# A change to a kernel

A Trainium2 kernel in raw Bass. Each change is traced through the code before it is run; then its result is given, and at the end why.

## The inputs

From the reference program:

~~~python
D_MODEL = 1024
BATCH = 1
SEQ = 2048
DEPTH = 1
ATTN_HEADS = 8
ATTN_KV_HEADS = 2
ATTN_HEAD_DIM = 64
Q_PER_KV = ATTN_HEADS // ATTN_KV_HEADS
WINDOW = 128
ATTN_BLOCK = WINDOW
ATTN_WIDTH = ATTN_HEADS * ATTN_HEAD_DIM
KV_WIDTH = ATTN_KV_HEADS * ATTN_HEAD_DIM
HGRN_HEADS = 4
HGRN_KEY_DIM = 128
HGRN_VAL_DIM = 128
HGRN_WIDTH = HGRN_HEADS * HGRN_VAL_DIM
HGRN_KEY_WIDTH = HGRN_HEADS * HGRN_KEY_DIM
HGRN_CHUNK = 32
MIX_WIDTH = ATTN_WIDTH + HGRN_WIDTH
IN_SPLITS = [ATTN_WIDTH, KV_WIDTH, KV_WIDTH, HGRN_KEY_WIDTH, HGRN_KEY_WIDTH, HGRN_WIDTH, HGRN_WIDTH]
IN_WIDTH = sum(IN_SPLITS)
N_GROUPS = 4
EXPERTS_PER_GROUP = 8
N_EXPERTS = N_GROUPS * EXPERTS_PER_GROUP
TOP_K = 2
EXPERT_FF = D_MODEL // 4
NORM_EPS = 1e-6
NEG_INF = -1e30
CHUNK = 64
N_LEFT_CHUNKS = 8
BAND = (N_LEFT_CHUNKS + 1) * CHUNK
A_HEADS = 8
A_HEAD_DIM = 64
A_WIDTH = A_HEADS * A_HEAD_DIM
REL_CLIP = 256
B_HEADS = 8
B_HEAD_DIM = 64
B_WIDTH = B_HEADS * B_HEAD_DIM
IDX_HEADS = 8
IDX_DIM = 32
def setup_inputs(seed=0):
    out = dict(first_inputs(seed))
    for name, value in second_inputs(seed + 1).items():
        if name != "x":
            out[name + "_2"] = value
    return out
def setup_inputs(seed=0):
    import zlib
    import numpy as np
    out = dict(_drawn_inputs(seed))
    spreads = {}
    factors = {'ln1_pre': 4.233,
     'ln1_post': 4.482,
     'ln2_post': 8.0,
     'attn_sinks': 3.5,
     'attn_out_norm': 5.726,
     'hgrn_lb': 8.0,
     'hgrn_out_norm': 7.426,
     'b_router_group': 8.0,
     'b_router_expert': 5.827,
     'norm_gain_2': 5.774,
     'b_merge_2': 8.0,
     'rel_bias_2': 8.0}
    for name, (base, spread) in spreads.items():
        noise = np.random.default_rng([zlib.crc32(name.encode()), seed]).standard_normal(out[name].shape)
        drawn = base * np.exp(spread * noise) if base else spread * noise
        out[name] = __import__('jax').numpy.asarray(drawn.astype(out[name].dtype))
    for name, factor in factors.items():
        out[name] = (out[name] * factor).astype(out[name].dtype)
    return out
~~~

## The kernel

This version passes the check below. Parts that the changes do not touch are left out, as marked.

~~~python
import math
from contextlib import ExitStack, contextmanager
import numpy as np
import concourse.bass as bass
from concourse import mybir
F32 = mybir.dt.float32
F32R = mybir.dt.float32r
I32 = mybir.dt.int32
U32 = mybir.dt.uint32
ALU = mybir.AluOpType
ACT = mybir.ActivationFunctionType
AX = mybir.AxisListType
P = 128
T = 2048
D = 1024
KD = D // P
NB = T // P
EPS = 1e-6
NEG = -1e30
GONE = -3e38
AH, AKV, HD = 8, 2, 64
# ... lines 22 to 29 left out
CW, LEFT = 64, 8
BAND = LEFT * CW + P
CLIP = 256
# ... lines 33 to 39 left out
C_ID, C_TRI, C_AFTER, C_BEFORE, C_ONES, C_CHUNK = range(6)
# ... lines 41 to 76 left out
    def sem(name):
        held.append(nc.alloc_semaphore(f"{stage}_{name}"))
        return held[-1]
# ... lines 80 to 88 left out
def settle(g, eng):
    eng.sem_inc(g.tick, 1)
def head(v, out, x):
    return v.tensor_copy(out.bitcast(F32R), x)
def rest(v, out, x, top):
    return v.tensor_tensor(out.bitcast(F32R), x, top, ALU.subtract)
def one_pass(nc, out, lhsT, rhs, **where):
    return nc.tensor.matmul(out, lhsT.bitcast(F32R), rhs.bitcast(F32R), **where)
# ... lines 97 to 100 left out
        sb = lambda n, s, d=F32: x.enter_context(nc.sbuf_tensor(n, s, d))
        sem = x.enter_context(semaphores(nc, "modulation"))
# ... lines 103 to 113 left out
        small, wload, sig, cact, mm, used, diags, grows = map(
            sem, "small_loaded ada_w_loaded c_sigmoid c_silu mod_product mod_added diag_ready gate_rows".split())
# ... lines 116 to 185 left out
def stage_project1(nc, g):
    with ExitStack() as x:
        sb = lambda n, s, d=F32: x.enter_context(nc.sbuf_tensor(n, s, d))
        sem = x.enter_context(semaphores(nc, "project1"))
# ... lines 190 to 204 left out
        pg = x.enter_context(nc.psum_tensor("p1_pg", [P, 6, 512], F32))
# ... lines 206 to 215 left out
                def load(i, u, uses, last):
                    sp.wait_ge(x_free, i + 1)
                    sp.dma_start(xb[:, u, :], g.x[0, bass.ds(i * P, P), :]).then_inc(x_loaded[u], 16)
# ... lines 219 to 277 left out
                def turn(i, u):
                    pe.wait_ge(xn_ready, i + 1)
                    pe.wait_ge(hT_ready, i + 1)
                    for k in range(KD):
                        last = nc.tensor.transpose(pt[:, k // 4, (k % 4) * P:(k % 4 + 1) * P], xn[:, k * P:(k + 1) * P], g.square[:, C_ID, :])
                    last.then_inc(t_done, 1)
# ... lines 284 to 359 left out
def overlapped(eng, n, step, ring=2):
# ... lines 361 to 375 left out
def stage_mix(nc, g):
    with ExitStack() as x:
        sb = lambda n, s, d=F32: x.enter_context(nc.sbuf_tensor(n, s, d))
        sem = x.enter_context(semaphores(nc, "mix"))
# ... lines 380 to 391 left out
        S = sb("m_scores", [P, 2, 2 * P])
        Pb = sb("m_probs", [P, 2, 2 * P])
        PT = sb("m_probsT", [P, 2, 2 * P])
# ... lines 395 to 400 left out
        at = sb("m_att", [P, AW])
# ... lines 402 to 410 left out
        bank = [x.enter_context(nc.psum_tensor(f"m_bank{b}", [P, 512], F32)) for b in range(8)]
        B0, B1, BS0, BS1, BPT, BO, X0, W0 = bank
        MX, NM, L, ES, RL, SSA, MSA, RSA, SSH, MSH, RSH, SST, MST, RST, SSX, RSX = range(16)
# ... lines 414 to 418 left out
        loaded, x_loaded = ([sem(f"{n}_{u}") for u in range(2)] for n in ("block_loaded", "x_loaded"))
# ... lines 420 to 430 left out
                def load(i, u, uses, last):
                    sp.wait_ge(s["front_free"], i + 1)
                    sp.dma_start(qT[0:HD, u, :, :], g.qaT.rearrange("(h d) t -> d h t", d=HD)[:, :, bass.ds(i * P, P)]).then_inc(loaded[u], 16)
                    sp.dma_start(kT[0:HD, u, :, :], g.kaT.rearrange("(h d) t -> d h t", d=HD)[:, :, bass.ds(i * P, 2 * P)]).then_inc(loaded[u], 16)
                    for n in range(AKV):
                        sp.dma_start(kT[HD:HD + 1, u, n, :], g.c_padflag[:, bass.ds(i * P + LEFT * CW - P, 2 * P)]).then_inc(loaded[u], 16)
                    sp.dma_start(vw[:, u, :, :], g.va[bass.ds(i * P, 2 * P), :].rearrange("(c p) n -> p c n", p=P)).then_inc(loaded[u], 16)
                    sp.dma_start(hx[:, u, :, :], g.hg5[bass.ds(i * P, P), :, :]).then_inc(loaded[u], 16)
                    sp.wait_ge(s["loads_free"], i + 1)
                    sp.dma_start(xb[:, u, :], g.x[0, bass.ds(i * P, P), :]).then_inc(x_loaded[u], 16)
# ... lines 441 to 601 left out
                act.sem_inc(s["pt_read"], 1)
                act.sem_inc(s["p_ready"], 2)
# ... lines 604 to 657 left out
                v.sem_inc(s["loads_free"], 2)
# ... lines 659 to 664 left out
                v.sem_inc(s["s_read"], 2)
                v.sem_inc(s["tp_done"], 2)
                v.sem_inc(s["pv_done"], 2)
                v.wait_ge(s["w_loaded"], 16 * 9)
                v.wait_ge(s["neg_ready"], 3)
                def rowmax(i, u, h):
                    v.wait_ge(s["qk_done"], AH * i + h + 1)
                    v.wait_ge(s["p_ready"], AH * i + h + 1)
                    settle(g, v)
                    nc.vector.tensor_tensor_reduce(S[:, h % 2, :], (BS0, BS1)[h % 2][:, 0:2 * P], alibi[:, h, :], 1.0, sinks[:, h:h + 1],
                                                   ALU.add, ALU.max, sm[:, MX, h:h + 1]).then_inc(s["s_read"], 1)
                    v.drain()
                    nc.vector.tensor_scalar(sm[:, NM, h:h + 1], sm[:, MX, h:h + 1], -1.0, None, ALU.mult).then_inc(s["nm_ready"], 1)
# ... lines 678 to 726 left out
                            v.sem_inc(s["loads_free"], 1)
# ... lines 728 to 769 left out
def stage_route(nc, g):
    with ExitStack() as x:
        sb = lambda n, s, d=F32: x.enter_context(nc.sbuf_tensor(n, s, d))
        sem = x.enter_context(semaphores(nc, "route"))
# ... lines 774 to 781 left out
        mx = sb("r_max", [P, 2, NB])
        first = sb("r_first", [P, NB])
# ... lines 784 to 791 left out
        pt = x.enter_context(nc.psum_tensor("r_total", [P, NB, NE], F32))
# ... lines 793 to 918 left out
def stage_experts(nc, g):
# ... lines 920 to 924 left out
    with ExitStack() as x:
        sb = lambda n, s, d=F32: x.enter_context(nc.sbuf_tensor(n, s, d))
        sem = x.enter_context(semaphores(nc, "experts"))
# ... lines 928 to 937 left out
        px = x.enter_context(nc.psum_tensor("e_px", [P, 2, 512], F32))
        ph = x.enter_context(nc.psum_tensor("e_ph", [P, 2, 512], F32))
        pa = x.enter_context(nc.psum_tensor("e_pa", [P, 512], F32))
        py = x.enter_context(nc.psum_tensor("e_py", [P, 2, 512], F32))
# ... lines 942 to 944 left out
        w_loaded, gathered, stored = ([sem(f"{n}_{u}") for u in range(RING)] for n in ("tile_w_loaded", "gathered", "tile_stored"))
# ... lines 946 to 948 left out
                def load(i, u, uses):
                    e = sp.value_load(g.tile_expert[0:1, bass.ds(i, 1)], min_val=0, max_val=NE - 1)
                    sp.wait_ge(s["w_free"], i + 1)
                    for n, w in enumerate((g.w_exp_gate, g.w_exp_up)):
                        sp.dma_start(wgu[:, u, :, n * FF:(n + 1) * FF], w[0, bass.ds(e, 1)].rearrange("o (k p) f -> p (o k) f", p=P)).then_inc(w_loaded[u], 16)
                    sp.dma_start(wd[:, u, :, :], g.w_exp_down[0, bass.ds(e, 1)].rearrange("o (k p) n -> p (o k) n", p=P)).then_inc(w_loaded[u], 16)
# ... lines 955 to 1055 left out
def stage_combine(nc, g):
    NW = BH * HD + 2 * HD + IH * ID + ID + IH
    CB = BH * HD + 2 * HD
    with ExitStack() as x:
        sb = lambda n, s, d=F32: x.enter_context(nc.sbuf_tensor(n, s, d))
        sem = x.enter_context(semaphores(nc, "combine"))
# ... lines 1062 to 1078 left out
        px = x.enter_context(nc.psum_tensor("b_px", [P, 2, 512], F32))
# ... lines 1080 to 1084 left out
        loaded, gathered, stored_f, stored_t = ([sem(f"{n}_{u}") for u in range(2)] for n in ("block_loaded", "block_gathered", "front_stored", "tail_stored"))
# ... lines 1086 to 1092 left out
                def load(i, u, uses, last):
                    sp.wait_ge(s["gather_free"], i + 1)
                    sp.dma_start(xb[:, u, :], g.x1[bass.ds(i * P, P), :]).then_inc(loaded[u], 16)
                    sp.dma_start(rope[:, u, :], g.c_rope[bass.ds(i * P, P), :]).then_inc(loaded[u], 16)
# ... lines 1097 to 1239 left out
def growing(eng, unit, body):
    for q in range(GROUPS):
        start = 4 * unit * (q * (q + 1) // 2)
        with eng.Fori(0, 2) as j:
            for u in range(2):
                body(4 * q + 2 * j + u, u, 2 * q + j + 1, start + (2 * j + u) * (unit * (q + 1)), q)
def stage_index_scores(nc, g):
    with ExitStack() as x:
        sb = lambda n, s, d=F32: x.enter_context(nc.sbuf_tensor(n, s, d))
        sem = x.enter_context(semaphores(nc, "index_scores"))
# ... lines 1250 to 1258 left out
        k_loaded, parts, dot, relu, acc, freed, sc_free = map(sem, "ik_loaded parts_ready dots_done relu_done accumulated loads_free score_free".split())
        loaded, stored = ([sem(f"{n}_{u}") for u in range(2)] for n in ("iq_loaded", "score_stored"))
        with nc.Block() as block:
# ... lines 1262 to 1266 left out
                def load(i, u, uses, at, q):
                    sp.wait_ge(freed, i + 1)
                    for n in range(4):
                        sp.dma_start(iq[n * ID:(n + 1) * ID, u, :, :], g.iqT.rearrange("(h d) t -> d h t", d=ID)[:, :, bass.ds(i * P, P)]).then_inc(loaded[u], 16)
                    sp.dma_start(iw[:, u, :], g.iw[bass.ds(i * P, P), :]).then_inc(loaded[u], 16)
                    sp.dma_start(caus[:, u, :], g.c_causal[bass.ds(i - 4 * q, 1), :, :].rearrange("o p n -> p (o n)")).then_inc(loaded[u], 16)
# ... lines 1273 to 1278 left out
                def body(i, u, uses, at, q):
                    pe.wait_ge(parts, i + 2)
                    for h in range(IH):
                        for c in range(q + 1):
                            n = h * (q + 1) + c
                            pe.wait_ge(relu, at + n + 1)
                            one_pass(nc, pl[n % 8][:, :], qs[:, u, h, :], ks[:, c * 512:(c + 1) * 512], start=True, stop=True).then_inc(dot, 1)
# ... lines 1286 to 1288 left out
                def body(i, u, uses, at, q):
                    for n in range(IH * (q + 1)):
                        act.wait_ge(dot, at + n + 1)
                        act.wait_ge(acc, at + n + 1)
                        nc.scalar.activation(rel[:, n % 4, :], pl[n % 8][:, :], ACT.Relu).then_inc(relu, 1)
                growing(act, IH, body)
            @block.vector
            def _(v):
# ... lines 1297 to 1307 left out
                def body(i, u, uses, at, q):
# ... lines 1309 to 1314 left out
                    for h in range(IH):
                        for c in range(q + 1):
                            cols = sc[:, u, c * 512:(c + 1) * 512]
# ... lines 1318 to 1329 left out
            def _(pool):
                def body(i, u, uses, at, q):
                    pool.wait_ge(freed, i + 3)
                    settle(g, pool)
                    n = 512 * (q + 1)
                    pool.dma_start(g.score[bass.ds(i * P, P), 0:n], sc[:, u, 0:n]).then_inc(stored[u], 16)
                    pool.wait_ge(stored[u], 16 * uses)
                    pool.sem_inc(sc_free, 1)
                growing(pool, IH, body)
def stage_select(nc, g):
    with ExitStack() as x:
        sb = lambda n, s, d=F32: x.enter_context(nc.sbuf_tensor(n, s, d))
        sem = x.enter_context(semaphores(nc, "select"))
# ... lines 1343 to 1355 left out
        bank = [x.enter_context(nc.psum_tensor(f"s_bank{n}", [P, 512], F32)) for n in range(8)]
        w1_loaded, w2_loaded, done, read, pen_ready, pen_stored, zeroed, zero_stored = map(
            sem, "w1_loaded w2_loaded group_done group_read penalty_ready penalty_stored zeroed zero_stored".split())
        sc_loaded, xT_loaded, stored = ([sem(f"{n}_{u}") for u in range(2)] for n in ("score_loaded", "xT_loaded", "stored"))
        wi = g.w_in_2[0].rearrange("(k p) n -> p k n", p=P)
        with nc.Block() as block:
            @block.sync
            def _(sp):
                sp.dma_start(bm[:], g.b_merge_2[0].rearrange("a (k p) -> p (a k)", p=P), allow_slow_non_contiguous=True).then_inc(w1_loaded, 16)
                def load(before, groups):
                    def body(i, u, uses, last):
                        sp.wait_ge(done, 10 + before + groups * (i - 1))
                        sp.dma_start(xT[:, u, :, :], g.xn3T.rearrange("(k p) t -> p k t", p=P)[:, :, bass.ds(i * P, P)]).then_inc(xT_loaded[u], 16)
                    return body
# ... lines 1370 to 1374 left out
            def _(pe):
# ... lines 1376 to 1379 left out
                def body(i, u, uses, last):
                    pe.wait_ge(xT_loaded[u], 16 * uses)
                    for q in range(5):
                        pe.wait_ge(read, 5 * i + q + 1)
                        b = bank[q]
                        for c in range(4) if q != 2 else (None,):
                            for k in range(KD):
                                if c is not None:
                                    at = q * 512 + c * P
# ... lines 1389 to 1395 left out
                def body2(i, u, uses, last):
                    pe.wait_ge(xT_loaded[u], 16 * uses + 16 * NB // 2)
                    for q in range(4):
                        pe.wait_ge(read, 5 * NB + 4 * i + q + 2)
                        for c in range(4):
                            for k in range(KD):
                                at = (q * 4 + c) * P
# ... lines 1403 to 1406 left out
            def _(act):
# ... lines 1408 to 1414 left out
                def body(i, u, uses, last):
# ... lines 1416 to 1423 left out
                    act.dma_start(g.va2[bass.ds(i * P + LEFT * CW, P), :], out[:, u, 1024:1536]).then_inc(stored[u], 16)
                    act.dma_start(g.sgaT.rearrange("(c p) t -> p c t", p=P)[:, :, bass.ds(i * P, P)], cut(3)).then_inc(stored[u], 16)
                    act.dma_start(g.sgbT.rearrange("(c p) t -> p c t", p=P)[:, :, bass.ds(i * P, P)], cut(4)).then_inc(stored[u], 16)
                pairs(act, NB, body)
                def body2(i, u, uses, last):
                    act.wait_ge(stored[u], 80 * (NB // 2 + 1) + 16 * (uses - 1))
                    for q in range(4):
                        act.wait_ge(done, 10 + 5 * NB + 4 * i + q + 1)
                        for c in range(4):
                            n = 4 * q + c
                            mm = nc.scalar.activation(out[:, u, n * P:(n + 1) * P], bank[q][:, c * P:(c + 1) * P], ACT.Sigmoid, bias=bm[:, n:n + 1])
# ... lines 1435 to 1441 left out
            def _(pool):
                def load(q):
                    n = 512 * (q + 1)
                    pool.dma_start(score[q % 2][:, :, 0:n], g.score[q * 512:(q + 1) * 512, 0:n].rearrange("(b p) n -> p b n", p=P)).then_inc(sc_loaded[q % 2], 16)
                load(0)
                load(1)
                for q in range(GROUPS):
                    n = 512 * (q + 1)
                    for b in range(4):
                        pool.wait_ge(pen_ready, 4 * q + b + 1)
                        pool.dma_start(g.pen[(4 * q + b) * P:(4 * q + b + 1) * P, 0:n], score[q % 2][:, b, 0:n]).then_inc(pen_stored, 16)
                    pool.wait_ge(pen_stored, 64 * (q + 1))
                    if q + 2 < GROUPS:
                        load(q + 2)
            @block.vector
            def _(v):
                V = nc.vector
                V.memset(out[:, 0, :], 0.0).then_inc(zeroed, 1)
                for q in range(GROUPS):
# ... lines 1461 to 1463 left out
                    def count_from(at_least, op=ALU.is_ge):
                        for b in range(4):
                            unread = work[:, b // 2, :].bitcast(mybir.dt.bfloat16)[:, b % 2 * T:b % 2 * T + n]
                            V.tensor_scalar(unread, s[:, b, 0:n], at_least(b), None, op, ALU.add, accum_out=count[:, b:b + 1])
# ... lines 1468 to 1472 left out
                    with v.Fori(0, 31):
# ... lines 1474 to 1481 left out
                    V.tensor_scalar(floor[:], least[:].bitcast(F32), 0.9 * NEG, None, ALU.max)
                    count_from(lambda b: least[:, b:b + 1].bitcast(F32), ALU.is_gt)
                    for b in range(4):
# ... lines 1485 to 1487 left out
                        V.tensor_tensor_scan(rank[:, 0:n], tie[:, 0:n], tie[:, 0:n], count[:, b:b + 1], ALU.add, ALU.bypass)
                        v.drain()
                        V.scalar_tensor_tensor(out=rank[:, 0:n], in0=rank[:, 0:n], scalar=float(TOPK), in1=tie[:, 0:n], op0=ALU.is_gt, op1=ALU.mult)
                        v.drain()
                        V.scalar_tensor_tensor(out=row, in0=row, scalar=floor[:, b:b + 1], in1=rank[:, 0:n], op0=ALU.is_lt, op1=ALU.max)
                        v.drain()
                        V.tensor_scalar(row, row, NEG, None, ALU.mult).then_inc(pen_ready, 1)
# ... lines 1495 to 1652 stand in the diff
                    act.wait_ge(ext_stored, 16)
                    every_query = bass.AP(tensor=g.rel_ext.tensor, offset=0, ap=[[0, P], [BAND + P, NH], [1, BAND + P]])
                    act.dma_start(g.rel_rows[:, :, :], every_query).then_inc(rows_stored, 16)
# ... lines 1656 to 1740 stand in the diff
        sem = x.enter_context(semaphores(nc, "output"))
        wab, wo = g.w_branches, g.w_last
        fg = sb("o_gain", [P, D])
        y = sb("o_y", [P, 2, 2, 4, P])
        gz = sb("o_gates", [P, 2, 2 * KD, P])
        xb = sb("o_x", [P, 2, D])
        mer = sb("o_merged", [P, 2, 2, KD, P])
# ... lines 1748 to 1751 left out
        pb = [x.enter_context(nc.psum_tensor(f"o_branch{n}", [P, 512], F32)) for n in range(4)]
        po = [x.enter_context(nc.psum_tensor(f"o_out{n}", [P, 512], F32)) for n in range(2)]
        w_loaded, half_ready, br, br_read, merged, out_done, out_read, res, ssq, msq, rs, freed, front_free = map(
            sem, "w_loaded half_ready branch_done branch_read merged out_done out_read residual sum_squares mean_square rs_ready loads_free front_free".split())
        loaded, x_loaded, stored = ([sem(f"{n}_{u}") for u in range(2)] for n in ("loaded", "x_loaded", "stored"))
        with nc.Block() as block:
            @block.sync
            def _(sp):
                sp.dma_start(fg[:], g.final_norm_gain_2.rearrange("(o n) -> o n", o=1).to_broadcast([P, D])).then_inc(w_loaded, 16)
                def load(i, u, uses, last):
                    sp.wait_ge(front_free, i + 1)
                    cols = bass.ds(i * P, P)
                    for n, src in enumerate((g.yaT, g.ybT)):
                        sp.dma_start(y[:, u, n, :, :], src.rearrange("(k p) t -> p k t", p=P)[:, :, cols]).then_inc(loaded[u], 16)
                    sp.dma_start(gz[:, u, :, :], g.gzT.rearrange("(k p) t -> p k t", p=P)[:, :, cols]).then_inc(loaded[u], 16)
                    sp.wait_ge(freed, i + 1)
                    sp.dma_start(xb[:, u, :], g.x2[cols, :]).then_inc(x_loaded[u], 16)
                pairs(sp, NB, load)
# ... lines 1770 to 1784 left out
            def _(pe):
# ... lines 1786 to 1788 left out
                def branches(i, u, uses):
                    pe.wait_ge(loaded[u], 48 * uses)
                    for n in range(2):
                        for m in range(2):
                            pe.wait_ge(br_read, 4 * i + 2 * n + m + 1)
                            for c in range(4):
                                for k in range(4):
                                    at = (4 * m + c) * P
                                    mm = nc.tensor.matmul(pb[2 * n + m][:, c * P:(c + 1) * P], wab[:, n, k, at:at + P], y[:, u, n, k, :], start=(k == 0), stop=(k == 3))
# ... lines 1798 to 1858 left out
_SCRATCH = dict(qaT=(AW, T), kaT=(KVW, P + T), va=(P + T, KVW), hg5=(T, 5, HW_), x1=(T, D), xn2=(T, D), ids=((NT * P, 1), I32), ys=(NT * P, D), x2=(T, D), xn3T=(D, T), qbT=(BH * HD, T), kbT=(HD, T),
                iqT=(IH * ID, T), ikT=(ID, T), vb=(T, HD), iw=(T, IH), score=(T, T), pen=(T, T),
                qa2T=(512, T), ka2T=(512, LEFT * CW + T), va2=(LEFT * CW + T, 512), sgaT=(512, T), sgbT=(512, T), gzT=(2 * D, T), rel_ext=(8, BAND + P), rel_rows=(P, 8, BAND + P), yaT=(512, T), ybT=(512, T))
def build(nc, g):
    with ExitStack() as x:
        sb = lambda n, s, d=F32: x.enter_context(nc.sbuf_tensor(n, s, d))
        g.square = sb("square", [P, 6, P])
        g.scale = sb("norm_scale", [P, 2, KD])
        g.shift = sb("norm_shift", [P, 2, KD])
        g.gate = sb("gate_rows", [P, 2, D])
# ... lines 1869 to 1910 left out
~~~

## The check

Each version is built for the chip and then run in the instruction-level simulator with its race detector on. The run must end, and the outputs must be finite and agree with the reference within bounds. A version can fail by a data race, a semaphore race, a deadlock, NaN or inf, wrong values, a read of memory that it has not written, or a refusal by the build. The simulator fills memory that was never written with NaN and refuses most reads of bytes that still belong to an earlier tile.

## Change 1, to the kernel above

~~~diff
--- before.py
+++ after.py
@@ -1495,158 +1495,176 @@
 def stage_attend(nc, g, banded):
     name = "banded" if banded else "sparse"
     NH = 8
+    PAIRS = NH // 2
     KW = BAND if banded else T
-    KT = LEFT * CW + T if banded else T
-    CUTS = 4 if banded else 2
-    PIECE = KT // CUTS
+    TILES = [min(BAND // P, i + 1) if banded else i + 1 for i in range(NB)]
+    WIDTHS = [[512] * (n // 4) + [P * (n % 4)] * (n % 4 > 0) for n in TILES]
+    first = [0]
+    for widths in WIDTHS:
+        first.append(first[-1] + NH * len(widths))
+    STEPS = [(i, p) for i in range(NB) for p in range(PAIRS)]
+    KH = NH if banded else 1
+    PIECE = 512
+    SB, TB, PB = 3, 3, 4
+    def piece(i, h, c):
+        return first[i] + h * len(WIDTHS[i]) + c
+    def turned(i, p, c, m):
+        return first[i] + 2 * (p * len(WIDTHS[i]) + c) + m
     with ExitStack() as x:
         sb = lambda n, s, d=F32: x.enter_context(nc.sbuf_tensor(f"{name}_{n}", s, d))
         sem = x.enter_context(semaphores(nc, name))
         q = sb("q", [P, 2, NH, P])
         q_parts = [sb(f"q_{part}", [P, 2, NH, P]) for part in ("head", "rest")]
-        raw = sb("k_raw", [P, CUTS, PIECE])
-        kk = sb("k", [P, NH if banded else 1, KT])
+        raw = sb("k_raw", [P, 2, PIECE])
+        kk = sb("k", [P, KH, T])
+        vv = sb("v", [P, NB, NH * HD if banded else HD])
         if banded:
-            flags = sb("flags", [1, 2 * 512])
-            minus = sb("minus", [1, P])
-            flags_raw = sb("flags_raw", [1, 2 * 512])
-            neg = sb("neg", [1, P])
-            vv = sb("v", [P, 2, KW // P, NH * HD])
             bias = sb("bias", [P, NH, KW])
             band = sb("band", [P, KW])
             ext = sb("ext", [NH, BAND + P])
             rev = sb("rev", [NH, 2 * CLIP + 1])
         else:
-            vv = sb("v", [P, T // P, HD])
             bias = sb("pen", [P, 2, T])
         gate = sb("gate", [P, 2, 4, P])
         S = sb("scores", [P, 2, KW])
-        Pb = sb("probs", [P, 2, KW])
-        PT = sb("probsT", [P, 2, 512])
+        Pb = sb("probs", [P, PB, KW])
+        PT = sb("probsT", [P, 4, 512])
         mx = sb("max", [P, 2, 8])
         L = sb("sums", [P, 2, NH])
         y = sb("gated", [P, 2, 4, P])
-        bs = [x.enter_context(nc.psum_tensor(f"{name}_s{n}", [P, 512], F32)) for n in range(4)]
-        bt = [x.enter_context(nc.psum_tensor(f"{name}_t{n}", [P, 512], F32)) for n in range(2)]
-        bo = x.enter_context(nc.psum_tensor(f"{name}_o", [P, 512], F32))
-        const, qk, s_read, m_ready, p_ready, tp, pt_read, pv, scaled, y_ready, freed, bias_ready, ext_stored, rows_stored, flag = map(
-            sem, "consts_loaded qk_done scores_read max_ready probs_ready probsT_done probsT_read pv_done probs_scaled gated loads_free bias_ready table_stored rows_stored flag_ready".split())
-        loaded, stored = ([sem(f"{n}_{u}") for u in range(2)] for n in ("loaded", "stored"))
-        q_loaded = [sem(f"q_loaded_{u}") for u in range(2)]
-        raw_loaded = [sem(f"raw_loaded_{u}") for u in range(CUTS)]
+        bs = [x.enter_context(nc.psum_tensor(f"{name}_s{n}", [P, 512], F32)) for n in range(SB)]
+        bt = [x.enter_context(nc.psum_tensor(f"{name}_t{n}", [P, 512], F32)) for n in range(TB)]
+        bo = [x.enter_context(nc.psum_tensor(f"{name}_o{n}", [P, 512], F32)) for n in range(2)]
+        const, qk, s_read, m_ready, p_ready, tp, pt_read, pv, scaled, y_ready, bias_ready, ext_stored, rows_stored = map(
+            sem, "consts_loaded qk_done scores_read max_ready probs_ready probsT_done probsT_read pv_done probs_scaled gated bias_ready table_stored rows_stored".split())
         q_ready, k_head, k_ready, raw_free = map(sem, "q_parts_ready k_heads_ready k_parts_ready raw_free".split())
-        LOADS = 3 if banded else 2
-        PIECES = CUTS * (NH if banded else 1)
+        q_loaded, pen_loaded, gate_loaded, stored, raw_loaded = ([sem(f"{n}_{u}") for u in range(2)] for n in ("q_loaded", "pen_loaded", "gate_loaded", "stored", "raw_loaded"))
+        v_loaded = [sem(f"v_loaded_{n}") for n in range(4)]
         yT = g.yaT if banded else g.ybT
-        def bank(h, c):
-            return 2 * (h % 2) + c if banded else c
-        def blocks(eng, body):
+        def k_prep(i):
             if banded:
-                for first, end, early in ((0, 2, True), (2, NB // 2, False)):
-                    with eng.Fori(first, end) as j:
-                        for u in range(2):
-                            body(2 * j + u, u, j + 1, (2 * j + u) * NH * 2, [512, P], early)
-            else:
-                growing(eng, NH, lambda i, u, uses, at, grp: body(i, u, uses, at, [512] * (grp + 1), False))
+                return [(i // 4 + 1, h) for h in range(3 * (i % 4), min(3 * (i % 4) + 3, NH))] if i < NB - 4 else []
+            return [(i // 4 + 1, 0)] if i % 4 == 0 and i < NB - 4 else []
         with nc.Block() as block:
             @block.sync
             def _(sp):
                 src = g.ka2T if banded else g.kbT
-                if not banded:
-                    sp.dma_start(vv[:], g.vb.rearrange("(c p) n -> p c n", p=P)).then_inc(const, 16)
-                for n in range(PIECES):
-                    sp.wait_ge(raw_free, n + 1)
+                pad = LEFT * CW if banded else 0
+                def load_k(grp, h):
+                    n = KH * grp + h
+                    if n >= 2:
+                        sp.wait_ge(raw_free, n - 1)
                     for part in range(2):
-                        sp.dma_start(raw[part * HD:(part + 1) * HD, n % CUTS, :],
-                                     src[(n // CUTS) * HD:(n // CUTS + 1) * HD, (n % CUTS) * PIECE:(n % CUTS + 1) * PIECE]).then_inc(raw_loaded[n % CUTS], 16)
-                def load(i, u, uses, at, widths, early):
-                    sp.wait_ge(freed, i + 1)
-                    n = sum(widths)
-                    src = g.qa2T if banded else g.qbT
+                        sp.dma_start(raw[part * HD:(part + 1) * HD, n % 2, :],
+                                     src[h * HD:(h + 1) * HD, pad + grp * PIECE:pad + (grp + 1) * PIECE]).then_inc(raw_loaded[n % 2], 16)
+                def load_v(grp):
+                    rows = (g.va2 if banded else g.vb)[pad + grp * 512:pad + (grp + 1) * 512, :]
+                    sp.dma_start(vv[:, 4 * grp:4 * grp + 4, :], rows.rearrange("(c p) n -> p c n", p=P)).then_inc(v_loaded[grp], 16)
+                def load_q(i):
+                    u, cols = i % 2, slice(i * P, (i + 1) * P)
+                    if i >= 2:
+                        sp.wait_ge(q_ready, i - 1)
                     for part in range(2):
-                        sp.dma_start(q[part * HD:(part + 1) * HD, u, :, :], src.rearrange("(h d) t -> d h t", d=HD)[:, :, bass.ds(i * P, P)]).then_inc(q_loaded[u], 16)
-                    sp.dma_start(gate[:, u, :, :], (g.sgaT if banded else g.sgbT).rearrange("(c p) t -> p c t", p=P)[:, :, bass.ds(i * P, P)]).then_inc(loaded[u], 16)
-                    if banded:
-                        for c in range(2):
-                            sp.dma_start(vv[:, u, 0:4, :] if c == 0 else vv[:, u, 4:5, :],
-                                         g.va2[bass.ds(i * P + 512 * c, 512 if c == 0 else P), :].rearrange("(c p) n -> p c n", p=P)).then_inc(loaded[u], 16)
-                    else:
-                        sp.dma_start(bias[:, u, 0:n], g.pen[bass.ds(i * P, P), 0:n]).then_inc(loaded[u], 16)
-                blocks(sp, load)
+                        sp.dma_start(q[part * HD:(part + 1) * HD, u, :, :], (g.qa2T if banded else g.qbT).rearrange("(h d) t -> d h t", d=HD)[:, :, cols]).then_inc(q_loaded[u], 16)
+                    if not banded:
+                        if i >= 2:
+                            sp.wait_ge(s_read, first[i - 1])
+                        sp.dma_start(bias[:, u, 0:P * TILES[i]], g.pen[cols, 0:P * TILES[i]]).then_inc(pen_loaded[u], 16)
+                    if i >= 2:
+                        sp.wait_ge(y_ready, i - 1)
+                    sp.dma_start(gate[:, u, :, :], (g.sgaT if banded else g.sgbT).rearrange("(c p) t -> p c t", p=P)[:, :, cols]).then_inc(gate_loaded[u], 16)
+                load_q(0)
+                for h in range(KH):
+                    load_k(0, h)
+                load_v(0)
+                load_q(1)
+                for grp in range(1, 4):
+                    load_v(grp)
+                for i in range(NB):
+                    for grp, h in k_prep(i):
+                        load_k(grp, h)
+                    if i + 2 < NB:
+                        load_q(i + 2)
                 if not banded:
                     for n, w in enumerate((g.w_branch_a_2, g.w_branch_b_2)):
                         sp.dma_start(g.w_branches[:, n, :, :], w[0].rearrange("(k p) n -> p k n", p=P)).then_inc(g.w_out_loaded, 16)
                     sp.dma_start(g.w_last[:], g.w_out_2[0].rearrange("(k p) n -> p k n", p=P)).then_inc(g.w_out_loaded, 16)
             @block.gpsimd
             def _(pool):
-                if banded:
-                    nc.gpsimd.memset(neg[:], NEG)
-                    pool.wait_ge(const, 48)
-                    pool.drain()
-                    head(nc.gpsimd, minus[:], neg[:])
-                    head(nc.gpsimd, flags[:], flags_raw[:]).then_inc(flag, 1)
-                def split(i, u, uses, at, widths, early):
-                    pool.wait_ge(q_loaded[u], 32 * uses)
-                    pool.wait_ge(freed, i + 1)
+                for i in range(NB):
+                    u = i % 2
+                    pool.wait_ge(q_loaded[u], 32 * (i // 2 + 1))
+                    if i >= 2:
+                        pool.wait_ge(qk, first[i - 1])
                     settle(g, pool)
                     head(nc.gpsimd, q_parts[0][:, u, :, :], q[:, u, :, :])
                     pool.drain()
                     rest(nc.gpsimd, q_parts[1][:, u, :, :], q[:, u, :, :], q_parts[0][:, u, :, :]).then_inc(q_ready, 1)
-                blocks(pool, split)
             @block.tensor
             def _(pe):
-                pe.wait_ge(const, 64 if banded else 16)
-                pe.wait_ge(k_ready, 1)
-                if banded:
-                    pe.wait_ge(flag, 1)
-                def body(i, u, uses, at, widths, early):
-                    nch = len(widths)
-                    pe.wait_ge(loaded[u], 16 * LOADS * uses)
-                    pe.wait_ge(q_ready, i + 1)
-                    def scores(h):
-                        for c, w in enumerate(widths):
-                            pe.wait_ge(s_read, at + (h - 1 if banded else h) * nch + 4)
-                            keys = kk[:, h, bass.ds(i * P + c * 512, w)] if banded else kk[:, 0, c * 512:c * 512 + w]
-                            flagged = early and c == 0
-                            one_pass(nc, bs[bank(h, c)][:, 0:w], q_parts[0][:, u, h, :], keys, start=True, stop=False)
-                            mm = one_pass(nc, bs[bank(h, c)][:, 0:w], q_parts[1][:, u, h, :], keys, start=False, stop=not flagged)
-                            if flagged:
-                                mm = one_pass(nc, bs[bank(h, c)][:, 0:w], minus[:, :], flags[:, bass.ds(i * P, w)], start=False, stop=True)
-                            mm.then_inc(qk, 1)
-                    def turn(h, c):
-                        n = h * nch + c
-                        if c == 0:
-                            pe.wait_ge(scaled, NH * i + h + 1)
-                        pe.wait_ge(pt_read, at + n + 1)
-                        for k in range(widths[c] // P):
-                            mm = nc.tensor.transpose(bt[n % 2][:, k * P:(k + 1) * P], Pb[:, h % 2, c * 512 + k * P:c * 512 + (k + 1) * P], g.square[:, C_ID, :])
-                        mm.then_inc(tp, 1)
-                    def values(h, c):
-                        n = h * nch + c
-                        pe.wait_ge(pt_read, at + n + 3)
-                        if h == 0 and c == 0:
-                            pe.wait_ge(y_ready, i + 1)
-                        for k in range(widths[c] // P):
-                            val = vv[:, u, 4 * c + k, h * HD:(h + 1) * HD] if banded else vv[:, 4 * c + k, :]
-                            mm = nc.tensor.matmul(bo[h % 2 * HD:(h % 2 + 1) * HD, h // 2 * P:(h // 2 + 1) * P], val, PT[:, n % 2, k * P:(k + 1) * P],
-                                                  start=(c == 0 and k == 0), stop=(c == nch - 1 and k == widths[c] // P - 1), tile_position=(0, h % 2 * HD))
-                        mm.then_inc(pv, 1)
-                    scores(0)
-                    scores(1)
-                    for h in range(NH):
-                        if h + 2 < NH:
-                            scores(h + 2)
-                        turn(h, 0)
-                        for c in range(1, nch):
-                            turn(h, c)
-                            values(h, c - 1)
-                        values(h, nch - 1)
-                blocks(pe, body)
+                def scores(i, h, c):
+                    n = piece(i, h, c)
+                    if h == 0 and c == 0:
+                        pe.wait_ge(q_ready, i + 1)
+                        if i % 4 == 0:
+                            pe.wait_ge(k_ready, KH * (i // 4 + 1))
+                    if n >= SB:
+                        pe.wait_ge(s_read, n - SB + 1)
+                    w = WIDTHS[i][c]
+                    at = P * (i + 1 - TILES[i]) + 512 * c
+                    keys = kk[:, h if banded else 0, at:at + w]
+                    one_pass(nc, bs[n % SB][:, 0:w], q_parts[0][:, i % 2, h, :], keys, start=True, stop=False)
+                    one_pass(nc, bs[n % SB][:, 0:w], q_parts[1][:, i % 2, h, :], keys, start=False, stop=True).then_inc(qk, 1)
+                def turn(i, p, c, m):
+                    n, h = turned(i, p, c, m), 2 * p + m
+                    if c == 0:
+                        pe.wait_ge(scaled, NH * i + h + 1)
+                    if n >= TB:
+                        pe.wait_ge(pt_read, n - TB + 1)
+                    for k in range(WIDTHS[i][c] // P):
+                        mm = nc.tensor.transpose(bt[n % TB][:, k * P:(k + 1) * P], Pb[:, h % PB, c * 512 + k * P:c * 512 + (k + 1) * P], g.square[:, C_ID, :])
+                    mm.then_inc(tp, 1)
+                def values(i, p, c):
+                    n = turned(i, p, c, 0)
+                    pe.wait_ge(pt_read, n + 2)
+                    if p == 0 and c == 0:
+                        if i % 4 == 0:
+                            pe.wait_ge(v_loaded[i // 4], 16)
+                        if i >= 2:
+                            pe.wait_ge(y_ready, i - 1)
+                    last = len(WIDTHS[i]) - 1
+                    tiles = WIDTHS[i][c] // P
+                    for k in range(tiles):
+                        for m in range(2):
+                            h = 2 * p + m
+                            tile = i + 1 - TILES[i] + 4 * c + k
+                            val = vv[:, tile, h * HD:(h + 1) * HD] if banded else vv[:, tile, :]
+                            mm = nc.tensor.matmul(bo[i % 2][m * HD:(m + 1) * HD, p * P:(p + 1) * P], val, PT[:, (n + m) % 4, k * P:(k + 1) * P],
+                                                  start=(c == 0 and k == 0), stop=(c == last and k == tiles - 1), tile_position=(0, m * HD))
+                    mm.then_inc(pv, 1)
+                for m in range(2):
+                    for c in range(len(WIDTHS[0])):
+                        scores(0, m, c)
+                for (i, p), ahead in zip(STEPS, STEPS[1:] + [None]):
+                    nch = len(WIDTHS[i])
+                    later = []
+                    if ahead:
+                        ni, np_ = ahead
+                        for c in range(len(WIDTHS[ni])):
+                            scores(ni, 2 * np_, c)
+                        later = list(range(len(WIDTHS[ni])))
+                    for c in range(nch):
+                        turn(i, p, c, 0)
+                        turn(i, p, c, 1)
+                        for n in later[2 * c:2 * c + 2] if c + 1 < nch else later[2 * c:]:
+                            scores(ni, 2 * np_ + 1, n)
+                        if c:
+                            values(i, p, c - 1)
+                    values(i, p, nch - 1)
             @block.scalar
             def _(act):
                 if banded:
                     act.dma_start(rev[:], g.rel_rev[0]).then_inc(const, 16)
-                    act.dma_start(flags_raw[:], g.c_padflag[:, 0:1024]).then_inc(const, 16)
                     act.dma_start(band[:], g.c_band[:, :]).then_inc(const, 16)
                     act.wait_ge(bias_ready, 1)
                     act.dma_start(g.rel_ext[:, :], ext[:]).then_inc(ext_stored, 16)
@@ -1656,85 +1674,105 @@
                     act.wait_ge(rows_stored, 16)
                     toeplitz = bass.AP(tensor=g.rel_rows.tensor, offset=P - 1, ap=[[NH * (BAND + P) - 1, P], [BAND + P, NH], [1, BAND]])
                     act.dma_start(bias[:], toeplitz).then_inc(const, 16)
-                for n in range(PIECES):
-                    act.wait_ge(raw_loaded[n % CUTS], 32 * (n // CUTS + 1))
-                    nc.scalar.activation(kk[:, n // CUTS, (n % CUTS) * PIECE:(n % CUTS + 1) * PIECE].bitcast(F32R), raw[:, n % CUTS, :], ACT.Copy).then_inc(k_head, 1)
-                act.sem_inc(pt_read, 2)
-                act.sem_inc(p_ready, 2)
-                act.sem_inc(s_read, 4)
+                def split_k(grp, h):
+                    n = KH * grp + h
+                    act.wait_ge(raw_loaded[n % 2], 32 * (n // 2 + 1))
+                    nc.scalar.activation(kk[:, h, grp * PIECE:(grp + 1) * PIECE].bitcast(F32R), raw[:, n % 2, :], ACT.Copy).then_inc(k_head, 1)
+                def probs(i, h):
+                    act.wait_ge(m_ready, NH * i + h + 1)
+                    if h >= PB:
+                        act.wait_ge(tp, turned(i, (h - PB) // 2, len(WIDTHS[i]) - 1, 1) + 1)
+                    elif i:
+                        act.wait_ge(tp, turned(i - 1, (h + PB) // 2, len(WIDTHS[i - 1]) - 1, 1) + 1)
+                    keys = P * TILES[i]
+                    nc.scalar.activation(Pb[:, h % PB, 0:keys], S[:, h % 2, 0:keys], ACT.Exp, bias=mx[:, h % 2, 7:8],
+                                         accum_out=L[:, i % 2, h:h + 1]).then_inc(p_ready, 1)
+                def evacuate(i, p, c, m):
+                    n, w = turned(i, p, c, m), WIDTHS[i][c]
+                    act.wait_ge(tp, n + 1)
+                    if n >= 4:
+                        act.wait_ge(pv, (n - 4) // 2 + 1)
+                    nc.scalar.activation(PT[:, n % 4, 0:w], bt[n % TB][:, 0:w], ACT.Copy).then_inc(pt_read, 1)
+                for h in range(KH):
+                    split_k(0, h)
+                probs(0, 0)
+                probs(0, 1)
+                for (i, p), ahead in zip(STEPS, STEPS[1:] + [None]):
+                    nch = len(WIDTHS[i])
+                    for c in range(nch):
+                        evacuate(i, p, c, 0)
+                        evacuate(i, p, c, 1)
+                        if ahead and c == min(1, nch - 1):
+                            probs(ahead[0], 2 * ahead[1])
+                        if ahead and c == min(2, nch - 1):
+                            probs(ahead[0], 2 * ahead[1] + 1)
+                    for grp, h in k_prep(i)[p - 1:p] if p else ():
+                        split_k(grp, h)
+                    if p == PAIRS - 1:
+                        act.wait_ge(y_ready, i + 1)
+                        act.dma_start(yT.rearrange("(c p) t -> p c t", p=P)[:, :, i * P:(i + 1) * P], y[:, i % 2, :, :]).then_inc(stored[i % 2], 16)
                 for u in range(2):
-                    act.sem_inc(stored[u], 16)
-                def body(i, u, uses, at, widths, early):
-                    nch, n_keys = len(widths), sum(widths)
-                    def probs(h):
-                        act.wait_ge(m_ready, NH * i + h + 1)
-                        act.wait_ge(tp, at + (h - 1) * nch + 8)
-                        nc.scalar.activation(Pb[:, h % 2, 0:n_keys], S[:, h % 2, 0:n_keys], ACT.Exp, bias=mx[:, h % 2, 7:8],
-                                             accum_out=L[:, u, h:h + 1]).then_inc(p_ready, 1)
-                    probs(0)
-                    for h in range(NH):
-                        if h + 1 < NH:
-                            probs(h + 1)
-                        for c, w in enumerate(widths):
-                            n = h * nch + c
-                            act.wait_ge(tp, at + n + 9)
-                            act.wait_ge(pv, at + n + 1)
-                            nc.scalar.activation(PT[:, n % 2, 0:w], bt[n % 2][:, 0:w], ACT.Copy).then_inc(pt_read, 1)
-                    act.wait_ge(y_ready, i + 2)
-                    act.dma_start(yT.rearrange("(c p) t -> p c t", p=P)[:, :, bass.ds(i * P, P)], y[:, u, :, :]).then_inc(stored[u], 16)
-                blocks(act, body)
-                for u in range(2):
-                    act.wait_ge(stored[u], 16 * (NB // 2 + 1))
+                    act.wait_ge(stored[u], 16 * (NB // 2))
             @block.vector
             def _(v):
                 V = nc.vector
-                v.sem_inc(freed, 2)
-                v.sem_inc(y_ready, 1)
-                v.sem_inc(tp, 8)
-                v.sem_inc(pv, 2)
-                v.sem_inc(raw_free, CUTS)
+                if banded:
+                    v.wait_ge(const, 32)
+                    V.tensor_copy(ext[:, 0:BAND - CLIP], rev[:, 0:1].to_broadcast([NH, BAND - CLIP]))
+                    V.tensor_copy(ext[:, BAND - CLIP:BAND - CLIP + CLIP + P - 1 + 1], rev[:, 1:CLIP + P + 1]).then_inc(bias_ready, 1)
+                def split_k(grp, h):
+                    n = KH * grp + h
+                    part = kk[HD:P, h, grp * PIECE:(grp + 1) * PIECE]
+                    v.wait_ge(k_head, n + 1)
+                    rest(V, part, raw[HD:P, n % 2, :], part).then_inc(raw_free, 1)
+                    v.drain().then_inc(k_ready, 1)
+                def rowmax(i, h):
+                    if h == 0 and not banded:
+                        v.wait_ge(pen_loaded[i % 2], 16 * (i // 2 + 1))
+                    if NH * i + h >= 2:
+                        v.wait_ge(p_ready, NH * i + h - 1)
+                    for c, w in enumerate(WIDTHS[i]):
+                        n = piece(i, h, c)
+                        v.wait_ge(qk, n + 1)
+                        settle(g, v)
+                        at = KW - P * TILES[i] + c * 512 if banded else c * 512
+                        add = bias[:, h if banded else i % 2, at:at + w]
+                        V.tensor_tensor_reduce(S[:, h % 2, c * 512:c * 512 + w], bs[n % SB][:, 0:w], add, 1.0, GONE, ALU.add, ALU.max,
+                                               mx[:, h % 2, c:c + 1]).then_inc(s_read, 1)
+                    v.drain()
+                    V.tensor_reduce(mx[:, h % 2, 7:8], mx[:, h % 2, 0:len(WIDTHS[i])], AX.X, ALU.max, negate=True).then_inc(m_ready, 1)
+                def scale(i, h):
+                    keys = P * TILES[i]
+                    v.wait_ge(p_ready, NH * i + h + 1)
+                    V.reciprocal(L[:, i % 2, h:h + 1], L[:, i % 2, h:h + 1])
+                    v.drain()
+                    V.tensor_scalar(Pb[:, h % PB, 0:keys], Pb[:, h % PB, 0:keys], L[:, i % 2, h:h + 1], None, ALU.mult).then_inc(scaled, 1)
+                for h in range(KH):
+                    split_k(0, h)
                 if banded:
                     v.wait_ge(const, 48)
-                    V.tensor_copy(ext[:, 0:BAND - CLIP], rev[:, 0:1].to_broadcast([NH, BAND - CLIP]))
-                    V.tensor_copy(ext[:, BAND - CLIP:BAND - CLIP + CLIP + P - 1 + 1], rev[:, 1:CLIP + P + 1]).then_inc(bias_ready, 1)
-                for n in range(PIECES):
-                    piece = kk[:, n // CUTS, (n % CUTS) * PIECE:(n % CUTS + 1) * PIECE]
-                    v.wait_ge(k_head, n + 1)
-                    rest(V, piece[HD:P, :], raw[HD:P, n % CUTS, :], piece[HD:P, :]).then_inc(raw_free, 1)
-                v.drain().then_inc(k_ready, 1)
-                if banded:
-                    v.wait_ge(const, 64)
                     V.tensor_tensor(bias[:], bias[:], band[:].unsqueeze(1).to_broadcast([P, NH, KW]), ALU.add)
                     v.drain()
-                def body(i, u, uses, at, widths, early):
-                    nch = len(widths)
-                    v.wait_ge(loaded[u], 16 * LOADS * uses)
-                    n_keys = sum(widths)
-                    def rowmax(h):
-                        v.wait_ge(p_ready, NH * i + h + 1)
-                        for c, w in enumerate(widths):
-                            v.wait_ge(qk, at + h * nch + c + 1)
-                            settle(g, v)
-                            add = bias[:, h, c * 512:c * 512 + w] if banded else bias[:, u, c * 512:c * 512 + w]
-                            V.tensor_tensor_reduce(S[:, h % 2, c * 512:c * 512 + w], bs[bank(h, c)][:, 0:w], add, 1.0, GONE, ALU.add, ALU.max,
-                                                   mx[:, h % 2, c:c + 1]).then_inc(s_read, 1)
-                        v.drain()
-                        V.tensor_reduce(mx[:, h % 2, 7:8], mx[:, h % 2, 0:nch], AX.X, ALU.max, negate=True).then_inc(m_ready, 1)
-                    def scale(h):
-                        v.wait_ge(p_ready, NH * i + h + 3)
-                        V.reciprocal(L[:, u, h:h + 1], L[:, u, h:h + 1])
-                        v.drain()
-                        V.tensor_scalar(Pb[:, h % 2, 0:n_keys], Pb[:, h % 2, 0:n_keys], L[:, u, h:h + 1], None, ALU.mult).then_inc(scaled, 1)
-                    rowmax(0)
-                    for h in range(1, NH):
-                        rowmax(h)
-                        scale(h - 1)
-                    scale(NH - 1)
-                    v.wait_ge(stored[u], 16 * uses)
-                    v.wait_ge(pv, at + NH * nch + 2)
-                    V.tensor_tensor(y[:, u, :, :], bo[:, :].rearrange("p (c t) -> p c t", c=4), gate[:, u, :, :], ALU.mult).then_inc(y_ready, 1)
-                    v.drain().then_inc(freed, 1)
-                blocks(v, body)
+                for h in range(2):
+                    rowmax(0, h)
+                for h in range(2):
+                    scale(0, h)
+                for (i, p), ahead in zip(STEPS, STEPS[1:] + [None]):
+                    if ahead:
+                        ni, np_ = ahead
+                        for m in range(2):
+                            rowmax(ni, 2 * np_ + m)
+                        for m in range(2):
+                            scale(ni, 2 * np_ + m)
+                    for grp, h in k_prep(i)[p - 1:p] if p else ():
+                        split_k(grp, h)
+                    if p == PAIRS - 1:
+                        u = i % 2
+                        v.wait_ge(gate_loaded[u], 16 * (i // 2 + 1))
+                        if i >= 2:
+                            v.wait_ge(stored[u], 16 * (i // 2))
+                        v.wait_ge(pv, first[i + 1] // 2)
+                        V.tensor_tensor(y[:, u, :, :], bo[u][:, :].rearrange("p (c t) -> p c t", c=4), gate[:, u, :, :], ALU.mult).then_inc(y_ready, 1)
 def stage_output(nc, g):
     with ExitStack() as x:
         sb = lambda n, s, d=F32: x.enter_context(nc.sbuf_tensor(n, s, d))
~~~

### Trace

1. The diff in order, all inside `stage_attend`:
- Set-up: static `TILES`, `WIDTHS`, `first` and `STEPS` replace runtime loops; `kk` drops the pad columns; `raw` has two slots of 512; `vv` becomes resident; the flag buffers go; `Pb` and `PT` get 4 slots.
- PSUM: `bs` 3 banks, `bt` 3, `bo` 2.
- Semaphores: separate `q_loaded`, `pen_loaded`, `gate_loaded`, `v_loaded`; the priming increments go.
- Sync: `load_k`, `load_v`, `load_q`. Pool: static split. PE: head pairs with one step of look-ahead.
- Scalar: `split_k`, `probs`, `evacuate`, output DMA. Vector: table, `split_k`, `rowmax`, `scale`, gating.

2. Space. PSUM is 3+3+2 = 8 tensors of 2 KiB, which is the 8 banks the Trainium skill gives in its PSUM page; the stages `mix` and `select` also hold 8.
Banded SBUF, old: 24576 (q and parts) + 10240 + 81920 + 9216 (flags) + 20480 + 20480 + 2560 + 5124 + 4096 + 5120 + 5120 + 4096 + 128 + 4096 = 197252 bytes.
New: 24576 + 4096 + 65536 + 32768 + 20480 + 2560 + 5124 + 4096 + 5120 + 10240 + 8192 + 128 + 4096 = 187012. It shrinks.
Sparse grows from 106624 to 123008. With `w_branches` and `w_last` (65536) and the printed globals (11392) that is 199936, below the 208644 that old banded already reached with those globals. The remaining allocations are left out, but nothing printed overflows.

3. Keys and masks. Banded i=0: one tile, `at`=0, bias offset 640-128=512. i=4: tiles 0..4, widths [512,128], `at`=0, bias offset 0. i=15: `at`=128*11=1408, ending at 2048. The bias offset drops exactly the columns left of the sequence, which the old flag matmul masked with NEG.
DRAM reads start at pad 512, where `va2` is stored at `i * P + LEFT * CW`.
Sparse: i=0 covers 128 keys, i=15 covers 2048. Dropped keys lie after the query tile; `floor` is at least 0.9*NEG, so those columns got NEG and exp gave 0. Values agree.

4. Key preparation. Banded n=0,1 load freely; n=2 waits `raw_free` 1, n=8 waits 7. `raw_free` is incremented by Vector's `rest`, which follows `k_head`, so both readers of the slot are done. `raw_loaded[n % 2]` at n=8 is 32*5, both DMAs of five uses.
Could a group be late? i=0 prepares heads 0,1,2 of group 1, i=1 3,4,5, i=2 6,7, i=3 none. `scores(4,0,0)` waits `k_ready` 16 in step (3,3); the 16th comes at (2,2). Sparse prepares at (0,1), (4,1), (8,1); the waits are 1,2,3,4. Closed.

5. Table start. `const` is 32 from `rev` and `band`; the Toeplitz DMA is issued only after `bias_ready`, so 32 cannot be met by it. Scalar reaches `split_k` after `rows_stored`, Vector reaches its own after `bias_ready`; no circle. Vector then waits 48 before adding `band`.

6. Query, penalty and gate slots. `load_q(2)` overwrites `q` slot 0 after `q_ready` 1. Pool overwrites `q_parts` after `qk >= first[i-1]`: all pieces of block i-2. The penalty waits `s_read >= first[i-1]`, the readers of the same slot. The gate waits `y_ready >= i-1`, block i-2's product.
Does Sync's queue order stall? Iteration i ends waiting for y of block i; `q(i+1)` was issued one iteration earlier. In banded i=0, `load_k` n=10 waits `raw_free` 9, given at step (0,1), so `load_q(2)` is issued before `scores(2,0,0)` is wanted at (1,3). It runs on.

7. Score banks. `scores` of piece n waits `s_read` n-2, so the reader of n-3 is finished. `rowmax` waits `qk` n+1, and for head number k waits `p_ready` k-1, which is the exponential of head k-2 on the same `S` and `mx` slot. The first two heads need none. Both semaphores have one incrementing engine.

8. Interleave, as a deadlock question. First trip: PE issues scores for heads 0 and 1 of block 0, Vector reduces, Scalar exponentiates, Vector scales.
Step (0,0): PE issues head 2's score, turns 0 and 1, head 3's score. Scalar evacuates 0,1 and does probs 2,3; Vector rowmax 2,3 then scales. Nothing points back.
Step with 2 chunks going to 3 (sparse i=7, p=3): c=0 issues later 0,1, c=1 issues later 2 before `values(0)`. Scalar evacuates both chunks and only then does both probs, whose maxima need just those scores.
Four chunks: later 0,1 at c=0 and 2,3 at c=1; probs for the second head come after chunk 2's evacuation, whose turn PE issues after those scores. 3 to 4 gives the same split; 1 to 2 issues both at c=0. Each edge goes forward.

9. Turned slots. `turn` n waits `pt_read` n-2, covering `bt` use n-3. `evacuate` n waits `pv` (n-4)//2+1; every `first` is a multiple of 8, so n and its partner share a value index. With four chunks, `evacuate` for c=2 needs `values(c=0)`, issued in PE's c=1 iteration; Scalar there blocks on `probs` only for maxima already fed. `values` waits `pt_read` n+2.

10. `Pb`. Head h waits for the last turn of the pair holding h-4; for h=0..3 of a later block that is pair 2 or 3 of block i-1. `turn` waits `scaled`, incremented in head order. `L[:, i % 2]` is rewritten only after `m_ready` of block i, after the drain behind the older scale. Ordered.

11. Output banks. Both heads' groups are open together in one bank. The skill's PSUM page makes the zero region bank × written quadrants: m=0 writes partitions 0-63, m=1 64-127, so neither `start` clears the other's bits. A later pair's `start` clears bits, not data, and pair p's sums are complete by then.
Different column tiles may share a bank, by the same page; both matmuls use row tile 0. The increment on the last m=1 matmul covers both, since TensorE completes in program order.
Bank reuse waits `y_ready` i-1. Vector reads at `pv >= first[i+1] // 2`: banded i=0 gives 4, one per pair. `y` reuse waits `stored` 16*(i//2): 16 at i=2. The last waits are 128 per slot, eight stores.

12. Value loads: four semaphores, each waited at i=0,4,8,12 before its tiles' first use. The removed `const` waits on PE guarded the flags and `vv`, now covered; `g.square` was never under `const`. New operands are legal: one PSUM input per reduction, and `rest` has both inputs starting at partition 64.

13. Forecast: no fault found. The riskiest new access is the pair of open groups in `bo[i % 2]` with bank reuse, closed by the quadrant split and `pe.wait_ge(y_ready, i - 1)`. The residue is the left-out allocations and the dense interleave.

Verdict before the run: it passes the check (chance of passing: 85 in 100).

### Result

The version passed the check. It also gave the right result on a Trainium2 chip.

## Why change 1 passed

A near version deadlocked:

~~~text
DeadlockException: Deadlock detected!
simulate(): machine quiescent with 5 timeline(s) still parked — deadlock:
  Core 0: PE waits for DVE, DVE waits for PE.
  The program has branches, so an instruction said to be still to come may never run.
  Core 0: PE is stuck at I-10500 (EventSemaphore, just before kernel.py:96): banded_k_parts_ready (Sem118) is 15 and must be >= 16. DVE I-14034 (Drain, just before kernel.py:1777) would add 1, but comes 23 instructions after I-14008, where DVE is stuck; 16 more instructions would add to it.
[cut]
~~~

From that version to this one:

~~~diff
--- before.py
+++ after.py
@@ -1544,5 +1544,5 @@
         def k_prep(i):
             if banded:
-                return [(i // 4 + 1, h) for h in (2 * (i % 4), 2 * (i % 4) + 1)] if i < NB - 4 else []
+                return [(i // 4 + 1, h) for h in range(3 * (i % 4), min(3 * (i % 4) + 3, NH))] if i < NB - 4 else []
             return [(i // 4 + 1, 0)] if i % 4 == 0 and i < NB - 4 else []
         with nc.Block() as block:
@@ -1707,7 +1707,6 @@
                         if ahead and c == min(2, nch - 1):
                             probs(ahead[0], 2 * ahead[1] + 1)
-                    if p % 2 == 1:
-                        for grp, h in k_prep(i)[p // 2:p // 2 + 1]:
-                            split_k(grp, h)
+                    for grp, h in k_prep(i)[p - 1:p] if p else ():
+                        split_k(grp, h)
                     if p == PAIRS - 1:
                         act.wait_ge(y_ready, i + 1)
@@ -1766,7 +1765,6 @@
                         for m in range(2):
                             scale(ni, 2 * np_ + m)
-                    if p % 2 == 1:
-                        for grp, h in k_prep(i)[p // 2:p // 2 + 1]:
-                            split_k(grp, h)
+                    for grp, h in k_prep(i)[p - 1:p] if p else ():
+                        split_k(grp, h)
                     if p == PAIRS - 1:
                         u = i % 2
~~~

The weakest place is the just-in-time key split. In step (3,3) PE issues `scores(4, 0, 0)`, which waits `pe.wait_ge(k_ready, KH * (i // 4 + 1))`, 16 in banded. Vector begins that step with `rowmax(4, 0)`, whose `qk` only that score can supply, and calls `split_k` afterwards. So all 16 drains must come before step (3,3).

The passing lines ensure it: `range(3 * (i % 4), min(3 * (i % 4) + 3, NH))` with `[p - 1:p]` gives blocks 0, 1, 2 heads 0-2, 3-5, 6-7, and the 16th drain falls in step (2,2).

The near version prepared two heads per block at p=1 and p=3, so head 7 of group 1 came in Vector's step (3,3), behind `rowmax(4, 0)`. The message agrees: `banded_k_parts_ready` is 15 (8 + 7), must be >= 16, and the DVE Drain that would add 1 comes 23 instructions after the point where DVE is stuck. The 16 further drains are groups 2 and 3. The message says that DVE waits for PE but not on which semaphore; between the 15th drain and the 16th, the first DVE wait that needs a score PE has not issued is `qk` in `rowmax(4, 0)`.

The rule comes from the code: an engine runs its stream in order, so an increment placed behind a wait that depends on it never comes.

The trace in hindsight. Step 4 decided it: it asked whether a group could be late and placed the 16th `k_ready` at (2,2) against a need at (3,3), the near version's exact fault. Recounting upholds the space totals and the waits.

One step has false words. Step 12: "The removed `const` waits on PE guarded the flags and `vv`". In banded, PE's use of the flags was guarded by `pe.wait_ge(flag, 1)` and `vv` by `loaded[u]`; `const` guarded `vv` only in sparse.

Step 2 rested on left-out allocations; the pass settles that the build fits. The pass also settles the interleave in the simulator. Step 13 named the open groups in `bo` as the riskiest access; step 4's margin is where the near version broke.

To carry over. When preparation of a later group is interleaved with look-ahead work, find the first look-ahead step that waits for the group's last increment, and check that the producer engine emits it before its own wait on that look-ahead.
